# A change to a kernel

A Trainium2 kernel in raw Bass. Each change is traced through the code before it is run; then its result is given, and at the end why.

## The inputs

From the reference program:

~~~python
D_MODEL = 1024
BATCH = 1
SEQ = 256
DEPTH = 2
CHUNK = 64
Q_BLOCK = 128
NORM_EPS = 1e-6
N_MIXERS = 2
N_GDN_LAYERS = (DEPTH + 1) // 2
N_MLA_LAYERS = DEPTH // 2
GDN_K_HEADS = D_MODEL // 128
GDN_V_HEADS = 2 * GDN_K_HEADS
GDN_HEAD_K = 128
GDN_HEAD_V = 128
GDN_CONV = 4
GDN_KEY_DIM = GDN_K_HEADS * GDN_HEAD_K
GDN_VAL_DIM = GDN_V_HEADS * GDN_HEAD_V
GDN_CONV_DIM = 2 * GDN_KEY_DIM + GDN_VAL_DIM
GDN_IN_DIM = GDN_CONV_DIM + GDN_VAL_DIM + 2 * GDN_V_HEADS
MLA_HEADS = D_MODEL // 128
MLA_Q_RANK = 3 * D_MODEL // 8
MLA_KV_RANK = D_MODEL // 4
MLA_NOPE = 128
MLA_ROPE = 64
MLA_V = 128
MLA_IN_DIM = MLA_Q_RANK + MLA_KV_RANK + MLA_ROPE
ROPE_BASE = 10000.0
D_FF = -(-8 * D_MODEL // (3 * 256)) * 256
HEAD_DIM = 64
ROPE_THETA = 10000.0
BLOCK = 128
NEG_INF = -1e30
DA_HEADS = D_MODEL // (2 * HEAD_DIM)
DA_QK = DA_HEADS * 2 * HEAD_DIM
DA_V = DA_HEADS * 2 * HEAD_DIM
WINDOW = 128
SW_HEADS = D_MODEL // HEAD_DIM
SW_KV_HEADS = 4
SW_GROUP = SW_HEADS // SW_KV_HEADS
def setup_inputs(seed=0):
    out = dict(first_inputs(seed))
    for name, value in second_inputs(seed + 1).items():
        if name != "x":
            out[name + "_2"] = value
    return out
def setup_inputs(seed=0):
    import zlib
    import numpy as np
    out = dict(_drawn_inputs(seed))
    spreads = {}
    factors = {'gdn_out_norm': 2.866,
     'mla_q_norm': 8.0,
     'mla_kv_norm': 6.503,
     'ffn_norm_2': 3.323,
     'da_q_norm_2': 5.159,
     'da_k_norm_2': 5.117,
     'da_subln_2': 3.762,
     'kv_norm_2': 8.0,
     'k_norm_2': 8.0,
     'sw_q_norm_2': 8.0,
     'sw_sinks_2': 24.132}
    for name, (base, spread) in spreads.items():
        noise = np.random.default_rng([zlib.crc32(name.encode()), seed]).standard_normal(out[name].shape)
        drawn = base * np.exp(spread * noise) if base else spread * noise
        out[name] = __import__('jax').numpy.asarray(drawn.astype(out[name].dtype))
    for name, factor in factors.items():
        out[name] = (out[name] * factor).astype(out[name].dtype)
    return out
~~~

## The kernel

This version passes the check below. Parts that the changes do not touch are left out, as marked.

~~~python
from contextlib import ExitStack
import math
import concourse.bass as bass
from concourse import mybir
F32 = mybir.dt.float32
F32R = mybir.dt.float32r
I32 = mybir.dt.int32
BF16 = mybir.dt.bfloat16
ALU = mybir.AluOpType
ACT = mybir.ActivationFunctionType
AX_X = mybir.AxisListType.X
P = 128
SEQ = 256
T = SEQ // P
D = 1024
# ... lines 16 to 18 left out
HALF = 512
CHUNK = 64
EPS = 1e-6
# ... lines 22 to 26 left out
GH = 4
# ... lines 28 to 35 left out
HD = 64
DA_HEADS, SW_HEADS, SW_KV = 8, 16, 4
LAMBDA_INIT = 0.8 - 0.6 * math.exp(-0.3 * 0)
RING = 4
SPLIT = 6
# ... lines 41 to 64 left out
class Signals:
    def __init__(self, sem):
# ... lines 67 to 106 left out
        self.sums = sem("sums")
# ... lines 108 to 175 left out
        self.da_copied = sem("da_copied")
        self.qk_scaled = sem("qk_scaled")
        self.qk_roped = sem("qk_roped")
        self.out_sq = sem("out_sq")
        self.lam_sums = sem("lam_sums")
        self.lam_ready = sem("lam_ready")
        self.da_normed = sem("da_normed")
# ... lines 183 to 201 left out
class Rounds:
    def __init__(self, sem, name, rounds, scale, masks, dv, by=None):
# ... lines 204 to 210 left out
        self.end = sem(f"{name}_end")
class Chain:
# ... lines 213 to 218 left out
    def wait(self):
        self.eng.wait_ge(self.sem, self.turn + self.n)
# ... lines 221 to 223 left out
    def end(self, times):
# ... lines 225 to 227 left out
def program(nc, a, out):
    with ExitStack() as ctx:
# ... lines 230 to 235 left out
        B = [psum[:, i * HALF:(i + 1) * HALF] for i in range(8)]
# ... lines 237 to 244 left out
        work = sb("work", 11648)
# ... lines 246 to 258 left out
        def view(region, at, *shape):
            n = 1
            for d in shape:
                n *= d
            flat = region[:, at:at + n]
            names = "abcd"[:len(shape)]
            if len(shape) == 1:
                return flat
            return flat.rearrange(f"p ({' '.join(names)}) -> p {' '.join(names)}",
                                  **{c: d for c, d in zip(names[1:], shape[1:])})
# ... lines 269 to 298 left out
        def gate_and_up(w, r, c):
            halves = w.rearrange("(k p) (m n) -> p k m n", p=P, m=2)
            return 2, HALF, halves[:, 2 * r:2 * r + 2, :, c * 256:(c + 1) * 256]
# ... lines 302 to 314 left out
        for g in range(-1, GROUPS):
# ... lines 316 to 318 left out
            if g >= 0:
                z_piece[g] = add(quarters(a["gdn_w_in"], [(QKV + g * HALF, HALF)]))
# ... lines 321 to 328 left out
        a_da = add(quarters(a["da_w_qkv"], of_width(6, HALF)))
        a_dout = add_projection(a["da_w_o"], 8)
        ffns.append(add_ffn(2, a["w_gate_up_2"][0], a["w_down_2"][0]))
        a_kv = add(quarters(a["w_kv"], of_width(1, HALF)))
        a_swq = add(quarters(a["sw_w_q"], of_width(2, HALF)))
# ... lines 334 to 338 left out
        sg = view(work, 0, 2, T, 256)
        xg = view(work, 1024, T, 2, HALF)
        xy = view(work, 3072, T, D)
        junk, junk_y = view(work, 5120, D), view(work, 6144, D)
# ... lines 343 to 348 left out
        def take(*shape):
# ... lines 350 to 352 left out
            v = view(work, w_at[0], *shape)
# ... lines 354 to 362 left out
        og_junk = view(work, w_at[0] - 2 * GH * GD, T, GH, GD)
        kq_junk = view(work, w_at[0], 2, T * GA, GD)
# ... lines 365 to 390 left out
        l_squares = view(work, 2048, T, QR + KVR)
        l_qrT = view(work, 7936, LH // 2, SEQ)
        lss, lat_rs = cell(2 * T), cell(2 * T)
        at_o = view(work, 0, T, D)
        at_oT = view(parts, 0, 2, 8, SEQ)
        at_s = view(work, 5632, 2, 2, 3 * P)
        at_pT = view(work, 7168, 2, 3 * P)
        at_maps = view(work, 4096, T, 2, P)
        nmax, esum, erecs = ([cell(4).rearrange("p (t j) -> p t j", t=T) for _ in range(2)] for _ in range(3))
        esink = [cell(4).rearrange("p (t j) -> p t j", t=T) for _ in range(4)]
        scratch = view(work, 6400, 4096)
        qk_sq = view(work, 6400, 2, T, HALF)
        rot = view(work, 8448, 4, T, HALF // 2)
        d_qk = view(arena, 0, T, 2048)
        d_v = view(arena, 4096, T, DA_HEADS, 129)
# ... lines 406 to 413 left out
        sw_squares = view(work, 2048, 3, T, HALF)
        q_by = cell(T * 16).rearrange("p (t n) -> p t n", t=T)
        hss = cell(64)
        out_rs = cell(2 * 4 * T).rearrange("p (b n) -> p b n", b=2)
# ... lines 418 to 421 left out
        rotary = view(work, 11264, 3, 2 * T, 32)
# ... lines 423 to 474 left out
        def split_high(act, n):
            if n >= len(pieces):
                return
            act.wait_ge(w_ready[n % RING], landings(n))
            if n >= SPLIT:
                act.wait_ge(s.piece_used, n - SPLIT + 1)
            if n in WEIGHT_GAINS:
                for q, row in enumerate(WEIGHT_GAINS[n]):
                    half = slice(q * HALF, (q + 1) * HALF)
                    last = nc.scalar.activation(piece_slot(w_high, n)[:, half], piece_slot(ring, n)[:, half], ACT.Copy,
                                                scale=gains[:, row:row + 1])
                last.then_inc(s.w_hi, 1)
                return
            nc.scalar.activation(piece_slot(w_high, n), piece_slot(ring, n), ACT.Copy).then_inc(s.w_hi, 1)
        def split_low(dve, n):
            if n >= len(pieces):
                return
            dve.wait_ge(s.w_hi, n + 1)
            if n in WEIGHT_GAINS:
                for q, row in enumerate(WEIGHT_GAINS[n]):
                    half = slice(q * HALF, (q + 1) * HALF)
                    last = nc.vector.scalar_tensor_tensor(piece_slot(w_low, n)[:, half], piece_slot(ring, n)[:, half], gains[:, row:row + 1],
                                                          piece_slot(w_high, n)[:, half].bitcast(F32), ALU.mult, ALU.subtract)
                last.then_inc(s.w_lo, 1)
                return
            nc.vector.tensor_tensor(piece_slot(w_low, n), piece_slot(ring, n), piece_slot(w_high, n).bitcast(F32),
                                    ALU.subtract).then_inc(s.w_lo, 1)
# ... lines 502 to 512 left out
        def transposed(eng, call):
            end = call.base + len(call.fills) - 1
            emptied(eng, end)
            if end:
                emptied(eng, end - 1)
# ... lines 518 to 525 left out
        def fill_banks(pe, call, ready=None):
            for n in range(len(call.fills)):
                if ready:
                    ready(n)
                fill_bank(pe, call, n)
        def empty_bank(eng, call, n, odd):
            outs = call.fills[n][1]
            g = call.base + n
            bank = B[call.banks[n % len(call.banks)]]
            if call.splits >= 0:
                if odd:
                    eng.wait_ge(s.tp_psum, g + 1)
                    for dst, col, n_cols, by in outs:
# ... lines 539 to 541 left out
                else:
                    eng.wait_ge(s.hi, call.splits + n + 1)
                    for dst, col, n_cols, by in outs:
# ... lines 545 to 552 left out
            for dst, col, n_cols, by in outs:
# ... lines 554 to 562 left out
        def pair_fills(source, dst, tiles, by=None):
            fills = []
            for f in range(0, tiles, 2):
# ... lines 566 to 568 left out
                fills.append((ins, [(to, 0, HALF, by)]))
            return fills
        def norm_fills(k):
            name, row = NORM_GAINS[k]
            fills = []
            for b in range(KC // 2):
                ins = [(hn[:, t, (2 * b + q) * P:(2 * b + q + 1) * P], q * SEQ + t * P) for q in range(2) for t in range(T)]
                outs = [(hT[:, :, 2 * b + q, :], q * SEQ, SEQ, gain(name, row + 2 * b + q)) for q in range(2)]
                fills.append((ins, outs))
# ... lines 578 to 580 left out
        tp_lo = add_transposes(pair_fills(lambda t, f: at_o[:, t, f * P:(f + 1) * P], at_oT, 8), [0, 1, 2, 3])
        tp_dq = add_transposes(pair_fills(lambda t, f: d_qk[:, t, f * P:(f + 1) * P], d_qT, 8)
                               + pair_fills(lambda t, f: d_qk[:, t, D + f * P:D + (f + 1) * P], d_kT, 8), [4, 5, 6, 7])
        tp_do = add_transposes(pair_fills(lambda t, f: at_o[:, t, f * P:(f + 1) * P], at_oT, 8, gain("da_subln_2", 0)), [0, 1, 2, 3])
        tp_sq = add_transposes(pair_fills(lambda t, f: w_k2[:, t, f, :, :].rearrange("p a n -> p (a n)"), w_kT, SW_KV)
                               + pair_fills(lambda t, f: w_q[:, t, f * P:(f + 1) * P], w_qT, 8), [4, 5, 6, 7, 0, 1])
        tp_so = add_transposes(pair_fills(lambda t, f: at_o[:, t, f * P:(f + 1) * P], at_oT, 8), [0, 1, 2, 3])
        lat_rounds = Rounds(sem, "la", LH // 2, (NOPE + ROPE) ** -0.5, (None, shade_mla), 128)
        da_rounds = Rounds(sem, "da", DA_HEADS, HD ** -0.5, (None, shade_causal), 128)
        sw_rounds = Rounds(sem, "sw", SW_HEADS // 2, HD ** -0.5, (shade_window, shade_causal), HD, q_by)
        def score_banks(u):
            return psum[:, 2 * u * HALF:(2 * u + 2) * HALF].rearrange("p (j n) -> p j n", j=2)
        def outputs_of(A):
            wide = A.dv + 1
            both_t = psum[:, 6 * HALF:8 * HALF].rearrange("p (t n) -> p t n", t=T)[:, :, 0:2 * wide]
            both_t = both_t.rearrange("p t (j n) -> p t j n", j=2)
            return both_t[:, :, :, 0:A.dv], both_t[:, :, :, A.dv]
# ... lines 598 to 603 left out
        da_chunks = [d_qk[:, :, c * HALF:(c + 1) * HALF] for c in range(4)]
        spare = consts[:, CONST["mask_sw"][0] + 2 * P:CONST["mask_sw"][0] + 3 * P]
        sw_tables = [[tile_.rearrange("p (t n) -> p t n", t=T) for tile_ in tiles_] for tiles_ in (
            [work[:, 11264 + 64 * q:11328 + 64 * q] for q in range(4)],
            [work[:, 11520 + 64 * q:11584 + 64 * q] for q in range(2)] + [spare[:, 64 * q:64 * q + 64] for q in range(2)])]
        def rotate_gained(own, tt, src, dst, tables, steps=(0, 1, 2), read=None):
            n = src.shape[2]
            (x1, x2), (o1, o2) = halves_of(src), halves_of(dst)
            m = [rot[:, q, 0:src.shape[1], 0:n * 32].rearrange("p t (g n) -> p t g n", n=32) for q in range(4)]
            for step in steps[:]:
                if step < 2:
                    for q in (2 * step, 2 * step + 1):
                        own(tt(m[q], (x1, x2, x2, x1)[q], tables[q].unsqueeze(2).to_broadcast([P, src.shape[1], n, 32]), ALU.mult))
                else:
                    own.wait()
                    if read:
# ... lines 620 to 626 stand in the diff
            return hss[:, c * 16:c * 16 + T * n].rearrange("p (t g) -> p t g", t=T)
        def rotate_maps(own, tt, at, side):
            x1, x2 = (at.rearrange("p t (h m two n) -> p t h m two n", m=2, two=2, n=32)[:, :, :, :, e, :] for e in range(2))
            m = [rot[:, q, :, :].rearrange("p t (h m n) -> p t h m n", m=2, n=32) for q in range(4)]
            for q, xx in enumerate((x1, x2, x2, x1)):
                for t in range(T):
                    table = da_tables[:, side, q, t, :, :].unsqueeze(1).to_broadcast([P, 4, 2, 32])
# ... lines 634 to 646 left out
        def rotate_chunk(own, tt, src, dst, pairs=halves_of, table=1):
# ... lines 648 to 674 left out
        def _(pe):
# ... lines 676 to 701 left out
            def by_tokens(n0, cols, acc, free=None, src=hT, k=None, per=2, before=None, half=None):
# ... lines 703 to 719 left out
                for t in range(T):
# ... lines 721 to 724 left out
                    for r in range(KC // per):
# ... lines 726 to 730 left out
                        elif r == 0 and not half:
# ... lines 732 to 735 left out
            def turned(v):
                return lambda b, n, t: v[:, b, n, t * P:(t + 1) * P]
            def projection(pr, src, k=None, ready=None, second=None):
                def part(n, t):
                    w = landed(pe, pr.first + n)
                    for h in range(2):
                        last = mm3(B[4 + 2 * t + h][:, :], [src(b, n, t) for b in range(2)],
                                   [w[b][:, 0, h * HALF:(h + 1) * HALF] for b in range(2)], n == 0, n == pr.nk - 1)
                    return last
                for n in range(pr.pieces - TAIL):
                    if ready:
                        ready(n)
                    part(n, 0)
                    if n == 0 and second:
                        second()
                    part(n, 1).then_inc(s.piece_used, 1)
                for t in range(T):
                    for n in range(pr.pieces - TAIL, pr.pieces):
                        if ready and t == 0:
                            ready(n)
# ... lines 756 to 760 left out
                    if t == 0:
                        last.then_inc(s.sums, 1)
# ... lines 763 to 859 left out
            def beside_level(g, lv):
# ... lines 861 to 867 left out
                elif lv == 2 and more:
# ... lines 869 to 871 left out
                elif lv == 3 and more:
                    tile(at + 4)
                    tile(at + 5)
                elif lv == 4:
# ... lines 876 to 879 left out
                elif lv == 5 and more:
# ... lines 881 to 928 left out
            def ffn(F, k, after=None):
# ... lines 930 to 945 left out
                for t in range(T):
                    turned_in(k, t)
                    for r in range(4):
# ... lines 949 to 951 left out
                        elif r == 0:
# ... lines 953 to 962 left out
                                last.then_inc(s.ffn_mm, 1)
                        last.then_inc(s.piece_used, 1)
                        if r == 1:
                            turn_hidden(c - 1)
                def hidden_in(n):
                    if n == 2:
                        turn_hidden(GU - 1)
# ... lines 970 to 976 stand in the diff
                        for n in range(len(q(i, 0, t))):
                            for j in range(2):
                                mm(B[2 * u + j][:, keys_of(t)], q(i, j, t)[n], k(i, j, t)[n], start=(n == 0), stop=False)
                        for j in range(2):
                            tiles_ = [(kt, A.masks[1 if kt == t else 0]) for kt in range(t + 1)]
                            tiles_ = [(kt, shade) for kt, shade in tiles_ if shade is not None]
                            for n, (kt, shade) in enumerate(tiles_):
                                last = mm(B[2 * u + j][:, (t + kt) * P:(t + kt + 1) * P], ident_b, shade, start=False,
                                          stop=(n == len(tiles_) - 1))
                    last.then_inc(A.scores, 1)
                def turned_maps(i):
                    for j in range(2):
                        pe.wait_ge(A.exps, i * 2 + j + 1)
                        for n in range(3):
                            last = nc.tensor.transpose(B[4 + j][:, n * P:(n + 1) * P], at_s[:, i % 2, j, n * P:(n + 1) * P], ident)
                        last.then_inc(A.pT_psum, 1)
                def values(i):
                    wide = A.dv + 1
                    if i:
                        pe.wait_ge(A.end, i)
                    for j in range(2):
                        pe.wait_ge(A.pT, i * 2 + j + 1)
                        for t in range(T):
                            for kt in range(t + 1):
                                last = mm(B[6 + t][:, j * wide:(j + 1) * wide], at_pT[:, j, (t + kt) * P:(t + kt + 1) * P],
                                          v(i, j, kt), start=(kt == 0), stop=(kt == t))
                    last.then_inc(A.o_psum, 1)
                def turned_out(n):
                    if first_in:
                        first_in(n)
                    else:
# ... lines 1008 to 1013 stand in the diff
                for i in range(A.rounds):
                    turned_maps(i)
                    if beside and beside(i):
                        values(i)
                        again()
                        scores(i + 2)
                        continue
                    if i + 2 < A.rounds:
                        scores(i + 2)
                    elif outs and i == A.rounds - 1:
# ... lines 1024 to 1026 left out
                if not outs:
                    return None
                def outputs_in(n):
                    for m, at in late:
                        if n == at:
                            turned_out(m)
                    if n % 2 == 0:
                        emptied(pe, outs.base + n // 2)
                return outputs_in
            def all_written(A):
                return lambda: pe.wait_ge(A.end, A.rounds)
            pe.wait_ge(s.ident_loaded, 16)
            pe.wait_ge(s.rows_loaded, 16 * 2)
            nc.tensor.transpose(B[0][:, 0:N_GAINS], work[0:N_GAINS, 0:P], ident[0:N_GAINS, 0:N_GAINS]).then_inc(s.table_psum, 1)
            nc.tensor.transpose(B[1][:, 0:P], work[:, P:2 * P], ident).then_inc(s.table_psum, 1)
# ... lines 1042 to 1150 left out
            lat_in = attention(lat_rounds,
# ... lines 1152 to 1154 left out
            projection(a_lout, turned(at_oT), 3, lat_in, all_written(lat_rounds))
            ffn(ffns[1], 3, 5)
            def turned_in_time(c):
                def before(r):
# ... lines 1159 to 1161 left out
                    if n < 4:
                        pe.wait_ge(s.da_copied, 6 + n)
                    pe.wait_ge(s.qk_roped, n // 2 + 1)
                    fill_bank(pe, tp_dq, n)
                    fill_bank(pe, tp_dq, n + 1)
                return before
            by_tokens(a_da, HALF, lambda t: B[t], k=5)
            for c in range(1, 6):
                by_tokens(a_da + 4 * c, HALF, lambda t: B[(2 * c + t) % 8],
                          lambda t: c >= 4 and pe.wait_ge(s.da_copied, 2 * c + t - 7), before=turned_in_time(c))
            emptied(pe, tp_dq.base + 4)
# ... lines 1173 to 1184 stand in the diff
                if r == 3:
                    pe.wait_ge(s.sw_roped, 1)
                    fill_bank(pe, tp_sq, 0)
                    fill_bank(pe, tp_sq, 1)
            def queries_turned(t, r):
                if (t, r) == (1, 2):
                    pe.wait_ge(s.q_roped, 1)
                    fill_bank(pe, tp_sq, 2)
                    fill_bank(pe, tp_sq, 3)
            by_tokens(a_kv, HALF, lambda t: B[t], k=7)
            by_tokens(a_swq, HALF, lambda t: B[2 + t], before=keys_turned)
            by_tokens(a_swq + 4, HALF, lambda t: B[t], lambda t: pe.wait_ge(s.sw_copied, t + 1), before=queries_turned, half=s.q_half)
# ... lines 1197 to 1210 left out
            outputs_in = attention(sw_rounds,
                                   lambda i, j, t: (w_qT[64 * j:64 * j + 64, i, t * P:(t + 1) * P],),
                                   lambda i, j, t: (w_kT[64 * j:64 * j + 64, i // 2, 0:(t + 1) * P],),
                                   lambda i, j, kt: w_v[:, kt, i // 2, :], tp_so, beside=later_queries, again=more_scores)
            projection(a_sout, turned(at_oT), 8, outputs_in, all_written(sw_rounds))
            ffn(ffns[3], 8)
        @block.scalar
        def _(act):
            f = nc.scalar.activation
            own = Chain(act, s.act_step)
            def norm0():
                f(warm[:, 0:1], seed[:, 8:9], ACT.Sqrt)
                for t in range(T):
                    act.wait_ge(s.x_loaded, 16)
                    f(hn[:, t, :], x[:, t, :], ACT.Square, accum_out=ssq[:, t:t + 1]).then_inc(s.sq_done, 1)
# ... lines 1226 to 1228 left out
                    cols = D if t == 0 else HALF
# ... lines 1230 to 1239 left out
            def square_sums(k, t):
# ... lines 1241 to 1243 left out
                last = f(junk, x[:, t, :], ACT.Square, accum_out=ssq[:, t:t + 1])
                if k == 5:
                    last = f(junk_y, xy[:, t, :], ACT.Square, accum_out=ssq_y[:, t:t + 1])
# ... lines 1247 to 1249 left out
            def projection(pr, k, done=0):
                end = pr.first + pr.pieces
                for n in range(pr.first + done, end - 3):
                    split_high(act, n + SPLIT)
                if k:
                    turned_high(k, 0)
                split_high(act, end - 3 + SPLIT)
                if k:
                    square_sums(k, 0)
                split_high(act, end - 2 + SPLIT)
                split_high(act, end - 1 + SPLIT)
# ... lines 1261 to 1263 left out
            def ffn(F, k, after=None):
# ... lines 1265 to 1277 left out
                for c in range(GU + 1):
# ... lines 1279 to 1283 left out
                    split_high(act, first + SPLIT)
                    split_high(act, first + 1 + SPLIT)
                    if c:
                        high(c - 1)
                    if c < GU:
                        split_high(act, first + 2 + SPLIT)
                        split_high(act, first + 3 + SPLIT)
                projection(F.down, after, 2)
            def attention(A, sink=False, beside=None):
                for i in range(A.rounds):
                    u = i % 2
                    act.wait_ge(A.max, i + 1)
                    if sink:
                        f(esink[i % 4], esink[i % 4], ACT.Exp)
                    for j in range(2):
                        for t in range(T):
                            scale = A.scale if A.by is None else A.by[:, t, 2 * i + j:2 * i + j + 1]
                            last = f(at_s[:, u, j, keys_of(t)], B[2 * u + j][:, keys_of(t)], ACT.Exp, scale=scale,
                                     bias=nmax[u][:, t, j:j + 1])
                        last.then_inc(A.exps, 1)
                    for j in range(2):
                        act.wait_ge(A.pT_psum, i * 2 + j + 1)
                        f(at_pT[:, j, :], B[4 + j][:, 0:3 * P], ACT.Copy).then_inc(A.pT, 1)
                    if beside:
                        beside(i)
            act.dma_start(consts[:, 0:P], a["consts"][:, 0:P]).then_inc(s.ident_loaded, 16)
            act.dma_start(work[0:N_GAINS, 0:P], a["gain_rows"]).then_inc(s.rows_loaded, 16)
            act.dma_start(work[:, P:2 * P], a["gdn_conv_w"].rearrange("k (t n) -> (k t) n", n=P)).then_inc(s.rows_loaded, 16)
            for n in range(SPLIT):
                split_high(act, n)
# ... lines 1314 to 1331 left out
            def tiles(*which):
                for i in which:
                    tap(i)
                for i in which:
                    split_high(act, tile_piece[i] + SPLIT)
# ... lines 1337 to 1340 left out
            def squares_kq(g):
# ... lines 1342 to 1344 left out
                for a_ in range(2):
                    for n in range(T * GA):
                        at = a_ * T * GA + n
                        f(kq_junk[:, a_, n, :], B[(4 if g else 2) + a_][:, n * P:(n + 1) * P], ACT.Square, accum_out=kq_ssq[g % 2][:, at:at + 1])
# ... lines 1349 to 1375 left out
            def output_squares(g):
                act.wait_ge(s.g_end, g + 1)
                for t in range(T):
                    for h in range(GH):
                        last = f(og_junk[:, t, h, :], gd_o[g][:, t, h * GD:(h + 1) * GD], ACT.Square,
                                 accum_out=oss[g % 2][:, t * GH + h:t * GH + h + 1])
                last.then_inc(s.og_sq, 1)
# ... lines 1383 to 1387 left out
            split_high(act, a_ba + SPLIT)
# ... lines 1389 to 1415 left out
            def beside_level(g, lv):
                more = g + 1 < GROUPS
                at = GROUP_TILES * (g + 1)
                if lv == 1 and g:
                    split_high(act, z_piece[g - 1] + 2 + SPLIT)
                    split_high(act, z_piece[g - 1] + 3 + SPLIT)
                    output_squares(g - 1)
                elif lv == 2:
# ... lines 1424 to 1426 left out
                elif lv == 3 and more:
# ... lines 1428 to 1430 left out
                elif lv == 4 and more:
# ... lines 1432 to 1434 left out
                elif lv == 5:
# ... lines 1436 to 1441 left out
                elif lv == 6 and more:
# ... lines 1443 to 1445 left out
            for g in range(GROUPS):
# ... lines 1447 to 1455 left out
                split_high(act, z_piece[g] + SPLIT)
                split_high(act, z_piece[g] + 1 + SPLIT)
            last_z = z_piece[GROUPS - 1]
            split_high(act, last_z + 2 + SPLIT)
            split_high(act, last_z + 3 + SPLIT)
            z_silu(GROUPS - 1)
            output_squares(GROUPS - 1)
            for n in range(6):
                split_high(act, a_gout.first + n + SPLIT)
# ... lines 1465 to 1467 left out
            def lengths(bank, first, cols, at):
                for t in range(T):
                    last = f(l_squares[:, t, first:first + cols], B[bank + t][:, 0:cols], ACT.Square, scale=rs[:, t:t + 1],
                             accum_out=lss[:, at + t:at + t + 1])
# ... lines 1472 to 1491 left out
            for n in range(4):
                split_high(act, a_kvl + n + SPLIT)
# ... lines 1494 to 1499 left out
            split_high(act, a_ql + SPLIT)
            normed(0, QR, KVR, T, 1)
            split_high(act, a_ql + 1 + SPLIT)
# ... lines 1503 to 1505 left out
            split_high(act, a_ql + 2 + SPLIT)
            used(act, a_ql + 3)
            lengths(2, 0, QR, 0)
            split_high(act, a_ql + 3 + SPLIT)
# ... lines 1510 to 1512 left out
            for n in range(2):
                split_high(act, a_kvup + n + SPLIT)
# ... lines 1515 to 1517 left out
            for n in range(2, 4):
                split_high(act, a_kvup + n + SPLIT)
            for c in range(2):
                queries_out(2 * c)
                queries_out(2 * c + 1)
                for n in range(3):
                    split_high(act, a_qup + 3 * c + n + SPLIT)
            empty_banks(act, tp_qr, 1)
            attention(lat_rounds)
# ... lines 1527 to 1529 left out
            def squared(c, bank, cols, before):
                if c >= 2:
                    act.wait_ge(s.hss_inv, before + c - 1)
                for t in range(T):
                    f(qk_sq[:, c % 2, t, 0:cols], bank(t)[:, 0:cols], ACT.Square, scale=rs[:, t:t + 1])
            def root(c, n, before):
                act.wait_ge(s.hss_inv, before + c + 1)
                f(chunk_stat(c, n), chunk_stat(c, n), ACT.Sqrt).then_inc(s.hss_ready, 1)
# ... lines 1538 to 1544 stand in the diff
                if n % 4 < 3:
                    continue
                if c == 0:
                    scaled_in(5)
                used(act, a_da + n)
                banks = [B[(2 * c + t) % 8] for t in range(T)]
                if c < 4:
                    squared(c, lambda t: banks[t], HALF, 0)
# ... lines 1553 to 1565 stand in the diff
            def queries_out(c, t):
                f(w_q[:, t, c * HALF:(c + 1) * HALF], B[(2 * c + t + 2) % 4][:, :], ACT.Copy, scale=rs[:, t:t + 1]).then_inc(s.sw_copied, 1)
            def query_squares(c, t):
                f(sw_squares[:, c, t, :], w_q[:, t, c * HALF:(c + 1) * HALF], ACT.Square).then_inc(s.sw_sq, 1)
            for n in range(12):
                if n == 7:
                    empty_bank(act, tp_sq, 1, 1)
                split_high(act, a_kv + n + SPLIT)
                if n == 3:
                    scaled_in(7)
                    used(act, a_kv + 3)
                    for t in range(T):
                        f(sw_squares[:, 2, t, 0:256], B[t][:, 0:256], ACT.Square, scale=rs[:, t:t + 1]).then_inc(s.sw_sq, 1)
# ... lines 1579 to 1581 left out
                elif n == 7:
# ... lines 1583 to 1597 left out
            attention(sw_rounds, True, lambda i: empty_bank(act, tp_sq, 5, 1) if i == 2 else None)
# ... lines 1599 to 1602 left out
        def _(dve):
            v = nc.vector
            own = Chain(dve, s.dve_step)
            ts, tt, stt = v.tensor_scalar, v.tensor_tensor, v.scalar_tensor_tensor
            def norm0():
                for t in range(T):
                    dve.wait_ge(s.sq_done, t + 1)
                    own(ts(inv[:, t:t + 1], ssq[:, t:t + 1], 1.0 / D, EPS, ALU.mult, ALU.add))
# ... lines 1611 to 1613 left out
                ts(hn[:, 1, HALF:D], x[:, 1, HALF:D], rstd[:, 1:2], None, ALU.mult).then_inc(s.hn_v, 1)
                empty_banks(dve, tp_norm0, 0)
            def residual(pr, t, done):
                if t == 0:
                    dve.wait_ge(s.sums, PROJECTIONS.index(pr.first) + 1)
                else:
                    used(dve, pr.first + pr.pieces - 1)
                for h in range(2):
                    at = x[:, t, h * HALF:(h + 1) * HALF]
# ... lines 1623 to 1641 left out
            def root_of(y, w):
                n_cols = w.shape[1]
                a, b = (c[:, 0:n_cols] for c in newton)
                own(ts(y.bitcast(I32), w.bitcast(I32), -0.5, MAGIC, ALU.mult, ALU.add))
                own.wait()
                for n in range(3):
                    own(stt(a, y, 0.25 ** n, y, ALU.mult, ALU.mult))
                    own.wait()
                    own(tt(b, a, w, ALU.mult))
                    own.wait()
                    own(stt(y, b, -3.0, y, ALU.add, ALU.mult))
                    own.wait()
                return ts(y, y, -0.125, None, ALU.mult)
            def inverse_roots(k):
                dve.wait_ge(s.ssq_done, 2 * TURN[k] + 2)
                own(ts(ssq, ssq, 1.0 / D, EPS, ALU.mult, ALU.add))
                own.wait()
                if k != 5:
                    root_of(rs, ssq).then_inc(s.rs_done, 1)
                    return
                own(root_of(rs_x, ssq))
# ... lines 1663 to 1667 left out
                own(ts(ssq_y, ssq_y, 1.0 / D, EPS, ALU.mult, ALU.add))
                own.wait()
                own(root_of(rs_y, ssq_y))
# ... lines 1671 to 1673 left out
                for t in range(T):
                    last = ts(x[:, t, :], xy[:, t, :], rs_x[:, t:t + 1], None, ALU.mult)
                last.then_inc(s.rs_done, 1)
            def projection(pr, k, done=0):
                end = pr.first + pr.pieces
                for n in range(pr.first + done, end - 4):
                    split_low(dve, n + SPLIT)
# ... lines 1681 to 1684 left out
                ready = s.y_ready if k == 5 else s.x_ready
                residual(pr, 0, ready)
                turned_low(k, 0)
                split_low(dve, end - 4 + SPLIT)
                split_low(dve, end - 3 + SPLIT)
                residual(pr, 1, ready)
                split_low(dve, end - 2 + SPLIT)
                split_low(dve, end - 1 + SPLIT)
                turned_low(k, 1)
                inverse_roots(k)
            def ffn(F, k, after=None):
# ... lines 1696 to 1706 left out
                for c in range(GU + 1):
# ... lines 1708 to 1710 left out
                    split_low(dve, first + SPLIT)
                    split_low(dve, first + 1 + SPLIT)
                    if c:
                        low(c - 1)
                    if c < GU:
                        split_low(dve, first + 2 + SPLIT)
                        split_low(dve, first + 3 + SPLIT)
                projection(F.down, after, 2)
            def attention(A, write, sink=False, turned=None, beside=None, between=None, ended=None):
                outs, sums = outputs_of(A)
                def maxima(i):
                    u = i % 2
                    dve.wait_ge(A.scores, i + 1)
                    for t in range(T):
                        own(v.reduce_max(nmax[u][:, t, :], score_banks(u)[:, :, keys_of(t)], AX_X))
                    own.wait()
                    if not sink:
                        ts(nmax[u], nmax[u], -A.scale, None, ALU.mult).then_inc(A.max, 1)
                        return
                    each = sinks[:, 2 * i:2 * i + 2].unsqueeze(1).to_broadcast([P, T, 2])
                    own(tt(nmax[u], nmax[u], A.by[:, :, 2 * i:2 * i + 2], ALU.mult))
                    own.wait()
                    own(tt(nmax[u], nmax[u], each, ALU.max))
                    own.wait()
                    own(tt(esink[i % 4], each, nmax[u], ALU.subtract))
                    own.wait()
                    ts(nmax[u], nmax[u], -1.0, None, ALU.mult).then_inc(A.max, 1)
                def finished(i):
                    u = i % 2
                    dve.wait_ge(A.o_psum, i + 1)
                    if sink:
                        own(tt(esum[u], sums, esink[i % 4], ALU.add))
                        own.wait()
                    own(v.reciprocal(erecs[u], esum[u] if sink else sums))
                    own.wait()
                    write(i, outs, erecs[u]).then_inc(A.end, 1)
                maxima(0)
                maxima(1)
                for i in range(A.rounds):
                    if between:
                        between(i)
                    if i + 2 < A.rounds:
                        maxima(i + 2)
                    elif turned and i == A.rounds - 1:
                        empty_bank(dve, turned, 0, 0)
                    finished(i)
                    if beside:
                        beside(i)
                if turned:
                    empty_bank(dve, turned, 1, 0)
                    if ended:
                        ended()
                    empty_banks(dve, turned, 0, 2)
            def per_map(e, dv):
                return e.unsqueeze(3).to_broadcast([P, T, 2, dv])
            def lengths(c, sq, n, d):
                own(v.reduce_sum(chunk_stat(c, n), groups(sq, d), AX_X))
                own.wait()
                own(ts(chunk_stat(c, n), chunk_stat(c, n), 1.0 / d, EPS, ALU.mult, ALU.add))
                own.wait()
                v.reciprocal(chunk_stat(c, n), chunk_stat(c, n)).then_inc(s.hss_inv, 1)
            def scaled(c, src, n, before):
                dve.wait_ge(s.hss_ready, before + c + 1)
                return tt(groups(src), groups(src), chunk_stat(c, n).unsqueeze(3).to_broadcast([P, T, n, HD]), ALU.mult)
# ... lines 1775 to 1787 left out
            for n in range(SPLIT):
                split_low(dve, n)
# ... lines 1790 to 1793 left out
            ts(sub, sub, 1.0 - LAMBDA_INIT, None, ALU.mult).then_inc(s.table_ready, 1)
# ... lines 1795 to 1808 left out
            def tiles(*which):
                for i in which:
                    conv(i)
                for i in which:
                    split_low(dve, tile_piece[i] + SPLIT)
            def scales(g):
                u = g % 2
                sums, y = kq_ssq[u], kq_root[u]
                n_k = T * GA
                dve.wait_ge(s.kq_sq, g + 1)
                own(ts(sums, sums, 1e-6, None, ALU.add))
                own.wait()
                own(root_of(y, sums))
                own(v.reciprocal(k_inv[u], sums[:, 0:n_k]))
                own.wait()
                own(tt(k_len[u], sums[:, 0:n_k], y[:, 0:n_k], ALU.mult))
                own(ts(q_inv[u], y[:, n_k:2 * n_k], GD ** -0.5, None, ALU.mult))
# ... lines 1826 to 1862 left out
            def output_roots(g):
                sums = oss[g % 2]
                dve.wait_ge(s.og_sq, g + 1)
                own(ts(sums, sums, 1.0 / GD, EPS, ALU.mult, ALU.add))
                own.wait()
                own(root_of(oss_root[g % 2], sums))
# ... lines 1869 to 1884 left out
            split_low(dve, a_ba + SPLIT)
# ... lines 1886 to 1901 left out
            for n in range(2):
                last = v.reduce_sum(lam[:, n:n + 1], lam_row[:, 128 * n:128 * n + 64], AX_X)
# ... lines 1904 to 1908 left out
            own(ts(lam[:, 3:4], lam[:, 2:3], -LAMBDA_INIT, None, ALU.add))
# ... lines 1910 to 1912 left out
            own(ts(beta, tmp32[2], 1.0, None, ALU.add))
# ... lines 1914 to 1924 left out
            own(ts(neg_eg1, eg1, -1.0, None, ALU.mult))
# ... lines 1926 to 1932 left out
            def beside_level(g, lv):
                more = g + 1 < GROUPS
                at = GROUP_TILES * (g + 1)
                if lv == 1:
                    if g:
                        split_low(dve, z_piece[g - 1] + 2 + SPLIT)
                        split_low(dve, z_piece[g - 1] + 3 + SPLIT)
                    query_products(g)
                elif lv == 2:
# ... lines 1942 to 1945 left out
                elif lv == 3:
# ... lines 1947 to 1950 left out
                elif lv == 4 and more:
                    tiles(at + 4, at + 5)
                elif lv == 5:
# ... lines 1954 to 1959 left out
                elif lv == 6 and more:
                    tiles(at + 7)
            for g in range(GROUPS):
# ... lines 1963 to 1987 left out
                split_low(dve, z_piece[g] + SPLIT)
# ... lines 1989 to 1994 left out
                split_low(dve, z_piece[g] + 1 + SPLIT)
# ... lines 1996 to 2004 left out
            split_low(dve, last_z + 2 + SPLIT)
            split_low(dve, last_z + 3 + SPLIT)
            output_roots(GROUPS - 1)
            gated(GROUPS - 1)
            for n in range(6):
                split_low(dve, a_gout.first + n + SPLIT)
# ... lines 2011 to 2013 left out
            def latent_roots(at, cols, done):
                dve.wait_ge(s.lss_done, done)
                own(ts(lss[:, at:at + T], lss[:, at:at + T], 1.0 / cols, EPS, ALU.mult, ALU.add))
                own.wait()
                own(root_of(lat_rs[:, at:at + T], lss[:, at:at + T]))
# ... lines 2019 to 2029 left out
            def queries_turned(c):
# ... lines 2031 to 2033 left out
                raw = psum[:, 6 * c * HALF:(6 * c + 2) * HALF].rearrange("p (t n) -> p t n", t=T)[:, :, 0:SEQ]
                rotate_chunk(own, tt, groups(raw), l_qr[:, :, 4 * c:4 * c + 4, :], evens_odds, 0).then_inc(s.qr_ready, 1)
            v.memset(l_v[:, :, :, P:P + 1], 1.0)
            for n in range(4):
                split_low(dve, a_kvl + n + SPLIT)
# ... lines 2039 to 2044 left out
            split_low(dve, a_ql + SPLIT)
            split_low(dve, a_ql + 1 + SPLIT)
            latents_low(kv_latents(), 1)
            split_low(dve, a_ql + 2 + SPLIT)
            latent_roots(0, QR, 2)
            split_low(dve, a_ql + 3 + SPLIT)
            values_out(0)
            for n in range(2):
                split_low(dve, a_kvup + n + SPLIT)
            latents_low(q_latents(), 2)
            values_out(1)
            for n in range(2, 4):
                split_low(dve, a_kvup + n + SPLIT)
            queries_turned(0)
            for n in range(3):
                split_low(dve, a_qup + n + SPLIT)
            queries_turned(1)
            empty_banks(dve, tp_qr, 0)
            for n in range(3, 6):
                split_low(dve, a_qup + n + SPLIT)
            def lat_write(i, outs, e):
                return tt(at_o[:, :, 2 * i * P:2 * (i + 1) * P].rearrange("p t (j n) -> p t j n", j=2), outs, per_map(e, P), ALU.mult)
            attention(lat_rounds, lat_write, turned=tp_lo)
            projection(a_lout, 3)
            ffn(ffns[1], 3, 5)
            v.memset(d_v[:, :, :, P:P + 1], 1.0)
            dve.wait_ge(s.da_tables, 1)
            for n in range(24):
                if n in (16, 18, 20, 23):
                    empty_bank(dve, tp_dq, {16: 0, 18: 2, 20: 4, 23: 6}[n], 0)
                split_low(dve, a_da + n + SPLIT)
                c = n // 4
                if n % 4 == 3 and c < 4:
                    dve.wait_ge(s.da_copied, 2 * c + 2)
                    lengths(c, qk_sq[:, c % 2, :, :], 8, HD)
                elif n % 4 == 1 and 1 <= c <= 4:
                    own(scaled(c - 1, da_chunks[c - 1], 8, 0))
                elif n % 4 == 2 and 1 <= c <= 4:
                    own.wait()
                    if c > 1:
                        dve.wait_ge(s.qk_roped, c - 1)
                    rotate_maps(own, tt, da_chunks[c - 1], (c - 1) // 2).then_inc(s.qk_roped, 1)
            def da_write(i, outs, e):
                own(ts(e[:, :, 1], e[:, :, 1], lam[:, 3:4], None, ALU.mult))
                own.wait()
# ... lines 2090 to 2118 stand in the diff
                at = chunk_stat(0, SW_KV)
                dve.wait_ge(s.sw_sq, T)
                own(v.reduce_sum(at, groups(sw_squares[:, 2, :, 0:256]), AX_X))
                own.wait()
                own(ts(at, at, 1.0 / HD, EPS, ALU.mult, ALU.add))
                own.wait()
                own(root_of(hss[:, 16:16 + T * SW_KV], hss[:, 0:T * SW_KV]))
                own.wait()
            def keys_roped():
                by = chunk_stat(1, SW_KV).unsqueeze(3).to_broadcast([P, T, SW_KV, HD])
# ... lines 2129 to 2134 left out
            def query_roots(c):
                at = chunk_stat(0, 8)
                dve.wait_ge(s.sw_sq, T + T * (c + 1))
                own(v.reduce_sum(at, groups(sw_squares[:, c, :, :]), AX_X))
                own.wait()
                own(ts(at, at, 1.0 / HD, EPS, ALU.mult, ALU.add))
                own.wait()
                own(root_of(hss[:, 16:16 + T * 8], hss[:, 0:T * 8]))
                own.wait()
                own(ts(q_by[:, :, 8 * c:8 * c + 8], chunk_stat(1, 8), HD ** -0.5, None, ALU.mult))
                own.wait()
            def queries_of(c, t=None):
                at = groups(w_q[:, :, c * HALF:(c + 1) * HALF])
# ... lines 2148 to 2150 left out
            for n in range(12):
                if n == 7:
                    empty_bank(dve, tp_sq, 0, 0)
                split_low(dve, a_kv + n + SPLIT)
# ... lines 2155 to 2157 left out
                elif n == 7:
# ... lines 2159 to 2168 left out
            def later_queries(i):
# ... lines 2170 to 2173 left out
                elif i == 1:
                    rotate_gained(own, tt, queries_of(1, 1), queries_of(1, 1), tables, (2,), lambda: dve.wait_ge(s.sw_sq, 6)).then_inc(s.q_roped, 1)
                    query_roots(1)
                elif i == 2:
                    empty_bank(dve, tp_sq, 4, 0)
            def sw_write(i, outs, e):
                return tt(at_o[:, :, i * P:(i + 1) * P].rearrange("p t (j n) -> p t j n", j=2), outs, per_map(e, HD), ALU.mult)
            attention(sw_rounds, sw_write, True, tp_so, between=later_queries)
# ... lines 2182 to 2184 left out
        def _(pool):
            gp = nc.gpsimd
            own = Chain(pool, s.pool_step)
            ts, tt, copy = gp.tensor_scalar, gp.tensor_tensor, gp.tensor_copy
# ... lines 2189 to 2192 left out
            for n in range(4):
                own(ts(ang[:, n, :], const("inv_freq"), posf[:, n:n + 1], None, ALU.mult))
            own.wait()
            own(ts(turn_, ang, 1.0 / (2 * math.pi), ROUND, ALU.mult, ALU.add))
            own.wait()
            own(ts(turn_, turn_, -ROUND, None, ALU.add))
            own.wait()
            for part in TWO_PI:
                own(ts(m1, turn_, -part, None, ALU.mult))
# ... lines 2202 to 2204 left out
            own(ts(turn_, ang, math.pi / 2, None, ALU.add))
            own.wait()
            own(ts(m1, turn_, 1.0 / (2 * math.pi), ROUND, ALU.mult, ALU.add))
            own.wait()
            own(ts(m1, m1, -ROUND, -2 * math.pi, ALU.add, ALU.mult))
# ... lines 2210 to 2212 left out
            own(ts(turn_, turn_, PI_IN, -PI_IN, ALU.min, ALU.max))
            ts(ang, ang, PI_IN, -PI_IN, ALU.min, ALU.max).then_inc(s.angles, 1)
# ... lines 2215 to 2226 left out
            def roped(chunks, gains_, before):
                for c, gain_ in enumerate(gains_):
# ... lines 2229 to 2231 left out
                    own(tt(at, at, gain_.unsqueeze(1).unsqueeze(1).to_broadcast([P, T, HALF // wide, wide]), ALU.mult))
# ... lines 2233 to 2249 left out
        at, cols = CONST[name]
# ... lines 2251 to 2288 left out
~~~

## The check

Each version is built for the chip and then run in the instruction-level simulator with its race detector on. The run must end, and the outputs must be finite and agree with the reference within bounds. A version can fail by a data race, a semaphore race, a deadlock, NaN or inf, wrong values, a read of memory that it has not written, or a refusal by the build. The simulator fills memory that was never written with NaN and refuses most reads of bytes that still belong to an earlier tile.

## Change 1, to the kernel above

~~~diff
--- before.py
+++ after.py
@@ -620,7 +620,7 @@
                         read()
                     own(tt(o1, m[0], m[1], ALU.subtract))
                     return tt(o2, m[2], m[3], ALU.add)
-        da_sq = view(work, 2048, 2, T, HALF)
+        da_sq = view(work, 2048, DA_HEADS, T, P)
         def half_heads(v, b):
             return v[:, :, b * HALF:(b + 1) * HALF].rearrange("p t (h n) -> p t h n", n=128)
         def chunk_stat(c, n):
@@ -970,7 +970,7 @@
                     if n % 2 == 0:
                         pe.wait_ge(s.ffn_act, at + n + 2)
                 projection(F.down, turned(aT), after, hidden_in)
-            def attention(A, q, k, v, outs=None, ready=None, first_in=None, late=((2, 0), (3, 2)), beside=None, again=None):
+            def attention(A, q, k, v, outs=None, ready=None, first_in=None, late=((2, 0), (3, 2)), beside=None, again=None, second=None):
                 def scores(i):
                     u = i % 2
                     for t in range(T):
@@ -1008,6 +1008,8 @@
                         pe.wait_ge(A.end, A.rounds * (n + 1) // 4)
                     fill_bank(pe, outs, n)
                 scores(0)
+                if second:
+                    second()
                 scores(1)
                 if ready:
                     ready()
@@ -1173,12 +1175,12 @@
             emptied(pe, tp_dq.base + 5)
             def da_in():
                 transposed(pe, tp_dq)
-            pe.wait_ge(s.da_copied, 12)
+            pe.wait_ge(s.da_copied, 10)
             outputs_in = attention(da_rounds,
                                    lambda i, j, t: (d_qT[64 * j:64 * j + 64, i, t * P:(t + 1) * P],),
                                    lambda i, j, t: (d_kT[64 * j:64 * j + 64, i, 0:(t + 1) * P],),
                                    lambda i, j, kt: d_v[:, kt, i, :], tp_do, da_in,
-                                   lambda n: pe.wait_ge(s.da_normed, n // 2 + 1), ((2, 3), (3, 3)))
+                                   lambda n: pe.wait_ge(s.da_normed, n // 2 + 1), ((2, 3), (3, 3)), second=lambda: pe.wait_ge(s.da_copied, 12))
             projection(a_dout, turned(at_oT), 6, outputs_in, all_written(da_rounds))
             ffn(ffns[2], 6, 7)
             def keys_turned(r):
@@ -1538,7 +1540,8 @@
             for n in range(24):
                 if n in (16, 18, 20, 23):
                     empty_bank(act, tp_dq, {16: 1, 18: 3, 20: 5, 23: 7}[n], 1)
-                split_high(act, a_da + n + SPLIT)
+                if n < 23:
+                    split_high(act, a_da + n + SPLIT)
                 c = n // 4
                 if n % 4 == 1 and 1 <= c <= 4:
                     root(c - 1, 8, 0)
@@ -1553,13 +1556,18 @@
                 for t in range(T):
                     dst = groups(d_qk[:, :, c * HALF:(c + 1) * HALF], P)[:, t] if c < 4 else d_v[:, t, 4 * c - 16:4 * c - 12, 0:P]
                     f(dst, quads(banks[t][:, :]), ACT.Copy, scale=rs[:, t:t + 1]).then_inc(s.da_copied, 1)
-            def output_squares(b):
-                act.wait_ge(da_rounds.end, 4 * b + 4)
-                f(da_sq[:, b, :, :], at_o[:, :, b * HALF:(b + 1) * HALF], ACT.Square).then_inc(s.out_sq, 1)
-            attention(da_rounds, beside=lambda i: output_squares(0) if i == 4 else None)
+            def output_squares(h):
+                act.wait_ge(da_rounds.end, h + 1)
+                for t in range(T):
+                    at = 16 * (h // 4) + 4 * t + h % 4
+                    last = f(da_sq[:, h, t, :], at_o[:, t, h * P:(h + 1) * P], ACT.Square, accum_out=hss[:, at:at + 1])
+                last.then_inc(s.out_sq, 1)
+            attention(da_rounds, beside=lambda i: output_squares(i - 2) if i >= 2 else None)
+            split_high(act, a_da + 23 + SPLIT)
             empty_bank(act, tp_do, 0, 1)
             empty_bank(act, tp_do, 1, 1)
-            output_squares(1)
+            for h in range(6, DA_HEADS):
+                output_squares(h)
             empty_banks(act, tp_do, 1, 2)
             projection(a_dout, 6)
             ffn(ffns[2], 6, 7)
@@ -2090,29 +2098,18 @@
                 own(tt(at_maps, outs, per_map(e, P), ALU.mult))
                 own.wait()
                 return tt(at_o[:, :, i * P:(i + 1) * P], at_maps[:, :, 0, :], at_maps[:, :, 1, :], ALU.add)
-            def output_sums(b):
-                at = chunk_stat(b, 4)
-                dve.wait_ge(s.out_sq, b + 1)
-                own(v.reduce_sum(at, da_sq[:, b, :, :].rearrange("p t (h n) -> p t h n", n=128), AX_X))
-                own.wait()
-                own(ts(at, at, 1.0 / 128, EPS, ALU.mult, ALU.add))
-                own.wait()
             def output_norm(b):
-                at, y = half_heads(at_o, b), out_rs[:, b, :]
-                own(root_of(y, hss[:, b * 16:b * 16 + 4 * T]))
+                sums, y, at = hss[:, b * 16:b * 16 + 4 * T], out_rs[:, b, :], half_heads(at_o, b)
+                dve.wait_ge(s.out_sq, 4 * b + 4)
+                own(ts(sums, sums, 1.0 / 128, EPS, ALU.mult, ALU.add))
+                own.wait()
+                own(root_of(y, sums))
                 own.wait()
                 by = y.rearrange("p (t h) -> p t h", t=T).unsqueeze(3).to_broadcast([P, T, 4, 128])
                 dve.wait_ge(da_rounds.end, 4 * b + 4)
                 tt(at, at, by, ALU.mult).then_inc(s.da_normed, 1)
-            def da_beside(i):
-                if i == 5:
-                    output_sums(0)
-                elif i == 6:
-                    output_norm(0)
-            def da_ended():
-                output_sums(1)
-                output_norm(1)
-            attention(da_rounds, da_write, turned=tp_do, beside=da_beside, ended=da_ended)
+            attention(da_rounds, da_write, turned=tp_do, between=lambda i: output_norm(0) if i == 6 else None,
+                      ended=lambda: output_norm(1))
             projection(a_dout, 6)
             ffn(ffns[2], 6, 7)
             def key_roots():
~~~

### Trace

1. The diff, in order.
 - `da_sq` becomes `view(work, 2048, DA_HEADS, T, P)`; before it was `2, T, HALF`. It lies in SBUF region `work`.
 - PE `attention` gains a `second` hook between `scores(0)` and `scores(1)`.
 - PE waits `da_copied` 10 before `scores(0)` and 12 before `scores(1)`. This concerns PSUM banks 0 to 3.
 - ACT, QKV loop: `split_high(act, a_da + n + SPLIT)` runs only for `n < 23`. This concerns `w_hi` and `w_high`.
 - ACT: `output_squares(h)` works per head, with `accum_out` into `hss` and `out_sq` now counted per head. It runs beside rounds 2 to 7. The held-back split for 23 and heads 6 and 7 come after the attention.
 - DVE: `output_sums`, `da_beside` and `da_ended` go. `output_norm(b)` takes its sums from `hss` and is called at `between` i == 6 and in `ended`.

2. `da_sq` size. The old view is 2·2·512 = 2048 elements and the new one 8·2·128 = 2048, both at `work` 2048 to 4096. `at_o` ends at 2048 (T·D) and `at_maps` starts at 4096. No new overlap appears.

3. Does the earlier `scores(0)` collide with banks still being read? `scores(0)` writes `B[0]` and `B[1]`. Chunk c, token tile t sits in bank (2c+t)%8, so c = 4 is in banks 0 and 1, and c = 5 in banks 2 and 3. `da_copied` gains one per (c, t) on ACT, in order of c. The value 10 therefore means c = 0..4 copied, including the readers of banks 0 and 1. `scores(1)` writes banks 2 and 3 after 12. The Trainium skill's PSUM page states collisions per bank and quadrant, and the two bank pairs differ. The matmuls of c = 5 go to banks 2 and 3 and are earlier in the PE queue, whose matmuls the TensorE page says complete in program order. This closes for the banks.

4. Operands of `scores(0)`: `d_qT[.., 0, ..]` and `d_kT[.., 0, ..]` come from fills 0 and 4 of `tp_dq`. Fill 4 is covered by `emptied(pe, tp_dq.base + 4)`, which stands ahead, as before. Nothing here depended on `da_copied` 12. `d_v` from c = 5 is read in `values`, which comes after the 12 wait. This closes.

5. The held-back split. ACT's `split_high(n)` ends in `.then_inc(s.w_hi, 1)`, one per piece in piece order. DVE's `split_low(dve, n)` opens with `dve.wait_ge(s.w_hi, n + 1)`. Let A = `a_da` and SPLIT = 6.
 - n = 0: ACT splits piece A+6, so `w_hi` becomes A+7. DVE waits for A+7 and is met.
 - n = 12: piece A+18, `w_hi` A+19, and DVE waits for A+19. Met.
 - n = 22: piece A+28, `w_hi` A+29. Met.
 - n = 23: ACT now skips, so `w_hi` stays at A+29.

6. Did the DVE loop change as well? It reads `for n in range(24):` with `split_low(dve, a_da + n + SPLIT)` unconditionally. No hunk covers it. The hunk offsets agree: the ACT hunk shifts lines by +8 and the next hunk begins at 2090 → 2098, so nothing was added or removed between them. At n = 23 DVE first does `empty_bank(dve, tp_dq, 6, 0)`, then `split_low(dve, A+29)`, which waits `w_hi` ≥ A+30.

7. Could that wait be skipped by `if n >= len(pieces): return`? `a_da = add(quarters(a["da_w_qkv"], of_width(6, HALF)))` has 24 pieces, A to A+23. After it come `a_dout` and more, so A+29 is a real piece, inside the projection `a_dout`. Both branches of `split_low` come after the wait, so `WEIGHT_GAINS` does not matter. The wait is executed.

8. When does ACT supply A+30? After the loop it finishes the copies of c = 5 and enters `attention(da_rounds, ...)`. At i = 0 it meets `act.wait_ge(A.max, i + 1)`, a wait for `max` ≥ 1. The new `split_high(act, a_da + 23 + SPLIT)` is placed after all eight rounds. `beside` calls only `output_squares`, which increments `out_sq`. So no `w_hi` increment can come before round 0 has its maximum.

9. Who supplies `A.max`? Only DVE, in `maxima(i)`: `ts(nmax[u], ...).then_inc(A.max, 1)`. For `da_rounds`, `maxima(0)` is the first act of DVE's `attention(da_rounds, da_write, ...)`, which follows the 24-trip loop on the same in-order stream. DVE is standing at `w_hi` ≥ A+30 inside that loop.

10. Can another engine break the ring? `w_hi` is incremented in `split_high`, which takes `act` and issues on `nc.scalar`. All its printed calls for pieces beyond A+28 come later in ACT's stream. PE can run `scores(0)` and `scores(1)` and then stops in `turned_maps(0)` on `A.exps`, which ACT has not raised. ACT waits for DVE and DVE waits for ACT, with no timing involved.

11. Is the state just before the ring reached? Without piece A+29, PE's c = 5 product uses A+20 to A+23, all split by n = 17. The tp_dq fills 6 and 7 wait on `qk_roped` 4 at most, raised by DVE at n = 18 (c = 4, n%4 = 2). ACT's bank 7 and DVE's bank 6 at n = 23 are therefore served. Both engines arrive at their two waits.

12. The rest, briefly. `at = 16*(h//4) + 4*t + h%4` matches `hss[:, b*16 : b*16 + 4*T]` read as `(t h)`; h = 0, t = 1 gives 4, and h = 7, t = 1 gives 16+4+3 = 23. The `hss` columns were last used by `scaled(3)`, ahead of `A.end` 1 on DVE, which ACT waits for. `output_norm(0)` needs `out_sq` 4, and ACT gives head 3 at i = 5, needing `end` 4, which DVE raises at i = 3. That order is consistent. `output_norm(1)` needs 8, raised after the rounds on ACT. These places hold on their own.

13. Weighing. The new norm bookkeeping, the hook and the bank waits close. The moved split does not: ACT holds back the `w_hi` increment until after the attention, while DVE's unchanged loop demands it before the attention can start. This cycle is certain on every schedule and precedes every access of the new output-norm code. The forecast is a hang, with DVE at `wait_ge(s.w_hi, A+30)` and ACT at `wait_ge(A.max, 1)`.

Verdict before the run: it deadlocks (chance of passing: 2 in 100).

### Result

The version deadlocked.

~~~text
DeadlockException: Deadlock detected!
simulate(): machine quiescent with 64 timeline(s) still parked — deadlock:
  core 0 I-11078: parked on SemWait { wait: SyncWait { sync_type: semaphore, id: 237, ant_name: Some("da_max"), wait_mode: sem_ge_imm, wait_value: Some(1), wait_reg: None }, receive_overhead_ns: 8 }
  core 0 I-14033: parked on SemWait { wait: SyncWait { sync_type: semaphore, id: 114, ant_name: Some("w_hi"), wait_mode: sem_ge_imm, wait_value: Some(253), wait_reg: None }, receive_overhead_ns: 7 }
[cut]
~~~

## Trying a fix

Steps 5 to 10 of the trace found this ring. I-14033 is parked on `w_hi` 253, which is A+30 with A = 223; I-11078 is parked on `da_max` 1. The message is cut after these. DVE must hold back its split of A+29 likewise.

~~~diff
--- before.py
+++ after.py
@@ -2081,5 +2081,6 @@
                 if n in (16, 18, 20, 23):
                     empty_bank(dve, tp_dq, {16: 0, 18: 2, 20: 4, 23: 6}[n], 0)
-                split_low(dve, a_da + n + SPLIT)
+                if n < 23:
+                    split_low(dve, a_da + n + SPLIT)
                 c = n // 4
                 if n % 4 == 3 and c < 4:
@@ -2111,4 +2112,5 @@
             attention(da_rounds, da_write, turned=tp_do, between=lambda i: output_norm(0) if i == 6 else None,
                       ended=lambda: output_norm(1))
+            split_low(dve, a_da + 23 + SPLIT)
             projection(a_dout, 6)
             ffn(ffns[2], 6, 7)
~~~

DVE reaches `maxima(0)` without `w_hi` 253, and both splitters keep piece order. PE needs A+29 only at piece 5 of `a_dout`; fills 2 and 3, for which DVE's attention waits, are issued at piece 3, so no new ring closes. The remaining risk lies in left-out loader and tail lines, and in the per-head sums, which the hang hid; their counts close, so a pass is likely. Chance of passing: 88 in 100.

The patched version passed the check.

The run confirms that guarding DVE's split at n = 23 and issuing it after the attention ends the ring; the patched version was not run on a chip. It cures the fault and keeps the change. Another place would be `ended`, ahead of `output_norm(1)`. The forecast's "only at piece 5" and "at piece 3" rest in part on the left-out `add_projection`, `empty_banks` and `TAIL`.

## Why change 1 failed

The rule comes from the code: each engine's stream is in order, and an increment must not stand behind a wait for something that the other engine gives only after its own wait for that increment. Before the change ACT's unconditional split at n = 23 stood ahead of its attention and fed DVE's wait inside the loop. A chip would hang too; the Trainium skill's page on debugging hangs lists unsatisfiable semaphore waits as a cause.

The trace in hindsight. Steps 5 to 9 decided it. Step 12 is false in "The `hss` columns were last used by `scaled(3)`": `chunk_stat(3, 8)` is columns 48 to 63, while columns 0 to 7 and 16 to 23 were last read by `scaled(0)` and `scaled(1)`. Those also precede `A.end` on DVE, so its finding stands. Step 8 is loose in "After the loop it finishes the copies of c = 5": those copies are inside the loop, in its last trip n = 23, which changes nothing in the ring. Step 6 is loose in "the ACT hunk shifts lines by +8": that hunk adds five lines, and +8 is the running offset after it; the finding that no line between was added or removed stands. Step 7 leans on the left-out `add_projection` for "inside the projection `a_dout`", and step 4 on the left-out `emptied`. The trace named no second fault, and the run showed none: the other places that it closed are in the patched version unchanged, and that version passed.

To carry over. When a change delays one engine's increment past a block, check every unchanged wait on that semaphore in the other engines, and whether the block itself needs, directly or through a third engine, something that the waiting engine issues only after that wait.
